# A change to a kernel

A Trainium2 kernel in Tile. Each change is traced through the code before it is run; then its result is given, and at the end why.

## The inputs

From the reference program:

~~~python
D_MODEL = 2048
BATCH = 1
SEQ = 256
DEPTH = 1
DEC_BATCH = 8
DEC_SEQ = 4
PAST_LEN = 2048
PAGE_SIZE = 128
D_CONV = D_MODEL // 2
N_CONV_GROUPS = 16
D_MLSTM = D_MODEL - D_CONV
N_HEADS = 4
HEAD_DIM = D_MLSTM // N_HEADS
CONV_K = 3
D_FF = 5632
CHUNK = 64
ALPHA = (2 * DEPTH) ** 0.25
BETA = (8 * DEPTH) ** -0.25
LN_EPS = 1e-5
IN_COLS = 3 * D_CONV + 4 * D_MLSTM + 2 * N_HEADS
kernel_name = "hymba_shortconv_mlstm_convffn_deepnorm_adaln_step"
_first_inputs = setup_inputs
_narrow_inputs = setup_inputs
~~~

The reference program's inputs, by name, type and shape:

~~~text
x_prompt: float32 [1, 256, 2048]
x_sample: float32 [8, 4, 2048]
c_prompt: float32 [1, 2048]
c_sample: float32 [8, 2048]
state_conv: float32 [1, 8, 2, 1024]
state_mlstm_C: float32 [1, 8, 4, 256, 256]
state_mlstm_n: float32 [1, 8, 4, 256]
state_mlstm_m: float32 [1, 8, 4]
state_ffn_conv: float32 [1, 8, 2, 5632]
w_ada: float32 [1, 2048, 12288]
b_ada: float32 [1, 12288]
w_in: float32 [1, 2048, 7176]
b_gate: float32 [1, 8]
w_conv: float32 [1, 3, 1024]
w_mh_norm: float32 [1, 1024]
w_out: float32 [1, 2048, 2048]
ln1_g: float32 [1, 2048]
ln1_b: float32 [1, 2048]
w_up: float32 [1, 2048, 11264]
w_ffn_conv: float32 [1, 3, 5632]
w_down: float32 [1, 5632, 2048]
ln2_g: float32 [1, 2048]
ln2_b: float32 [1, 2048]
~~~

## The kernel

This version passes the check below. Parts that the changes do not touch are left out, as marked.

~~~python
import numpy as np
import concourse.bass as bass
import concourse.tile as tile
import concourse.bacc as bacc
from concourse import mybir
from concourse.bass_utils import run_bass_kernel_spmd
F32 = mybir.dt.float32
F32R = mybir.dt.float32r
AF = mybir.ActivationFunctionType
ALU = mybir.AluOpType
P = 128
NP = 256
NB = 8
TS = 4
NS = NB * TS
N = NP + NS
KB = 16
H = 4
FT = 44
PARTS = [(0, 15), (15, 30), (30, 44)]
RAWB = 7
HALFB = 4
LOOK = 2
ALPHA = 2.0 ** 0.25
EPS = 1e-5
NEG = -1.0e30
HALO = NP + 2 + NB * (TS + 2)
SHIFT0 = 6
SQ_PAIRS = 16
GROUPS = [(0, 2), (2, 4), (4, 8), (8, 12), (12, 16)]
SC1, SH1, G1, SC2, SH2, G2 = range(6)
SHIFT_TILES = 11
LATE = 15
KOUT = 6
PREHI = 3
VAR_FILL = 99
U2_DVE = 2
SPLITS = (1, 3)
BIAS_AHEAD = 3
LN1_POOL = {1, 3, 5, 7, 9, 11, 13}
LN2_ROLES = "vgvvgvgvvgvgvvvd"
STORES = [(0,), (1, 2), (3, 4, 5), (6, 7, 8), (9, 10, 11), (12, 13, 14), (15,)]
RES0 = 8
RES1 = 12
G2_EARLY = 13
G2_WAIT = 8
C_FIRST = 4
C_LAST = 4
ADA_HEAD = 10
ADA_CONV = 14
AHEAD = [0, 1.5, 2, 2.5, 2.5]
SLAB = 86
Q0, K0, V0, O0 = 24, 32, 40, 48
HEAD = [("in", m) for m in range(Q0, Q0 + 24)] + [("in", 16 + c) for c in range(8)]
def plan():
    blocks = []
    def seg(lst):
        out = []
        for i in range(0, len(lst), 16):
            out.append(("w", len(blocks) // 16 + i // 16))
        blocks.extend(lst)
        return out
    def mix(a, b):
        out = []
        ia = 0
        for i, x in enumerate(b):
            while ia < len(a) and ia * len(b) <= i * len(a):
                out.append(a[ia])
                ia += 1
            out.append(x)
        return out + a[ia:]
    def ada(u):
        kb = {2: 4, 4: 2, 16: 1}[UNITS[u][2]]
        return [("a", u, kc * kb, kb) for kc in range(16 // kb)]
    def merge(w, a, pos):
        q = sorted([(i, 1, x) for i, x in enumerate(w)] + [(p, 0, x) for p, x in zip(pos, a)],
                   key=lambda t: t[:2])
        return [x for _, _, x in q]
    ng = len(GROUPS)
    w, starts = [], []
    for g, (ka, kb) in enumerate(GROUPS):
        starts.append(len(w))
        if g == ng - 1:
            w += seg([("gate", 0, k) for k in range(KB)])
        w += seg([(t[0], t[1], k) for t in HEAD for k in range(ka, kb)])
    a, pos = [], []
    at = 0.0
    for u in range(1, ng):
        part = ada(u)
        end = starts[u] - AHEAD[u]
        a += part
        pos += [at + (end - at) * (i + 1) / len(part) for i in range(len(part))]
        at = end
    rest = ada(ng) + ada(ng + 1) + ada(ng + 2)
    n = min(ADA_HEAD, len(rest))
    a += rest[:n]
    pos += [at + (len(w) - at) * (i + 1) / (n + 1) for i in range(n)]
    items = ada(0) + merge(w, a, pos)
    rest = rest[n:]
    w = []
    for c in range(8):
        for m in (16 + c, 8 + c, c):
            if ("in", m) not in HEAD:
                w += seg([("in", m, k) for k in range(KB)])
    cs = [("c", b) for b in range(NB)]
    pos = [C_FIRST + (len(w) - C_LAST - C_FIRST) * b / NB for b in range(NB)]
    n = ADA_CONV
    pos += [len(w) * (i + 0.7) / n for i in range(n)]
# ... lines 109 to 129 left out
UNITS = [("h", a, b - a) for a, b in GROUPS] + [("f", t, 16) for t in (G1, SC2, SH2, G2)]
ADA_ORDER = {SH1: 0, SC1: 1, G1: 2, SH2: 3, SC2: 4, G2: 5}
class Cols:
    def __init__(self):
        self.parts, self.off = [], {}
        self.n = 0
    def add(self, name, arr):
        arr = np.asarray(arr, np.float32).reshape(P, -1)
        self.off[name] = (self.n, self.n + arr.shape[1])
        self.parts.append(arr)
        self.n += arr.shape[1]
def feat(a):
    a = np.asarray(a)
    f = a.shape[-1] // P
    a = a.reshape(a.shape[:-1] + (f, P))
    return np.moveaxis(np.moveaxis(a, -1, 0), -1, 1)
def constants():
# ... lines 147 to 151 left out
    causal_s = np.tile(np.where(ok, 0.0, NEG).astype(np.float32), (H, 1))
# ... lines 153 to 164 left out
def body(tc, d, off, items, blocks):
    nc = tc.nc
    V, A, G, T = nc.vector, nc.scalar, nc.gpsimd, nc.tensor
    from contextlib import ExitStack
    ctx = ExitStack()
    with ctx:
        pers = ctx.enter_context(tc.tile_pool(name="pers", bufs=1))
        slab = ctx.enter_context(tc.tile_pool(name="slab", bufs=SLAB))
        rawp = ctx.enter_context(tc.tile_pool(name="raw", bufs=RAWB))
        hip = ctx.enter_context(tc.tile_pool(name="hi", bufs=HALFB))
        lop = ctx.enter_context(tc.tile_pool(name="lo", bufs=HALFB))
        halop = ctx.enter_context(tc.tile_pool(name="halo", bufs=3))
        accp = ctx.enter_context(tc.tile_pool(name="acc", bufs=3, space=bass.MemoryType.PSUM))
        adap = ctx.enter_context(tc.tile_pool(name="adap", bufs=1, space=bass.MemoryType.PSUM))
        misc = ctx.enter_context(tc.tile_pool(name="misc", bufs=4, space=bass.MemoryType.PSUM))
        ctx.enter_context(tc.manual_schedule())
        uid = [0]
        def nm(s):
            uid[0] += 1
            return f"{s}_{uid[0]}"
        def st(name, dt=F32):
            return slab.tile([P, N], dt, tag="t", name=nm(name))
        def mps(name, n=512):
            return misc.tile([P, n], F32, tag="m", name=nm(name))
        def aps(name):
            return accp.tile([P, N], F32, tag="acc", name=nm(name))
        def smp(ap):
            return ap[:, NP:N].rearrange("p (b t) -> p b t", t=TS)
        def bc_t(ap):
            return ap.unsqueeze(2).to_broadcast([P, NB, TS])
        small = pers.tile([P, off["_n"]], F32, name="small")
        def sm(name):
            a, b = off[name]
            return small[:, a:b]
        cut = off["_first"]
        xin = []
        xd = d["xT"]
        A.dma_start(out=small[:, 0:cut], in_=d["small"][:, 0:cut])
        for i, a in enumerate(range(0, KB, 3)):
            b = min(a + 3, KB)
            xt = (hip, lop)[i % 2].tile([P, b - a, N], F32, tag="w", name=nm("xin"))
            nc.sync.dma_start(out=xt, in_=xd[:, a:b])
            xin += [xt[:, j] for j in range(b - a)]
        pos = [0, 0]
        raws, halves = {}, {}
        emitted = [0, 0]
        live = [0]
# ... lines 212 to 217 left out
        for i, it in enumerate(items):
            if it[0] == "w":
                first_half[i] = len(hlist)
                hlist += [(i, 0), (i, 1)]
            if it[0] != "c":
                it_index[i] = c
                c += 1
        def load():
            while emitted[0] < len(items) and live[0] < RAWB:
                i = emitted[0]
                it = items[i]
                if i == 8:
                    nc.sync.dma_start(out=small[:, cut:], in_=d["small"][:, cut:])
                r = rawp.tile([P, 2048], F32, tag="r", name=nm("raw"))
                src = d["wst"][it_index[i]] if it[0] != "c" else d["cst"][it[1]]
                nc.sync.dma_start(out=r, in_=src)
                raws[i] = r
                live[0] += 1
                emitted[0] += 1
        def free():
            live[0] -= 1
            load()
        his = {}
        def split_hi(n):
            if n not in his:
                i, hf = hlist[n]
                his[n] = hip.tile([P, 1024], F32R, tag="w", name=nm("whi"))
                A.copy(his[n], raws[i][:, hf * 1024:(hf + 1) * 1024])
                return his[n]
            return his.pop(n)
        def split_to(n):
            while emitted[1] < min(n + 1, len(hlist)) and hlist[emitted[1]][0] < barrier[0]:
                i, hf = hlist[emitted[1]]
                if i not in raws:
                    return
                r = raws[i][:, hf * 1024:(hf + 1) * 1024]
                hi = split_hi(emitted[1])
                lo = lop.tile([P, 1024], F32R, tag="w", name=nm("wlo"))
                V.tensor_tensor(lo, r, hi.bitcast(F32), ALU.subtract)
                halves[emitted[1]] = (hi, lo)
                emitted[1] += 1
                if hf == 1:
                    raws.pop(i)
                    free()
        def side(gen):
            s = [0, gen, False]
            sides.append(s)
            return s
# ... lines 266 to 277 left out
        def drain(s):
            while not s[2]:
                try:
                    next(s[1])
                except StopIteration:
                    s[2] = True
                    sides.remove(s)
        csil = pers.tile([P, KB, 32], F32, name="csil")
        mod = pers.tile([P, 6, KB, 9], F32, name="mod")
        ones = pers.tile([P, P], F32, name="ones")
        badd = pers.tile([P, 6, KB], F32, name="badd")
# ... lines 289 to 293 left out
        def ada_item(it, r):
# ... lines 295 to 297 left out
            if k0 == 0:
                ada_ps[u] = adap.tile([P, 512], F32, tag="a", name=nm("adaps"))
# ... lines 300 to 306 left out
            if k0 + kn == 16:
                ada_done[u] = s = side(ada_finish(u))
                s[0] = next(s[1])
        def ada_finish(unit):
            kind, first, nb = UNITS[unit]
            n = P * nb // 2 if kind == "h" else 512
            ps = ada_ps.pop(unit)
            t = []
            for i in range(0, n, 256):
                s = st("adat")
                w = min(256, n - i)
                V.tensor_copy(s[:, 0:w], ps[:, i:i + w])
                t.append(s)
            yield 6
            nbs = n // P
            tp = mps("adatp")
            for b in range(nbs):
                T.transpose(tp[:, b * P:(b + 1) * P], t[b // 2][:, (b % 2) * P:(b % 2 + 1) * P], ident)
            for b in range(nbs):
                src = tp[:, b * P:(b + 1) * P].rearrange("p (s j) -> p s j", j=32)[:, :, 0:9]
                if kind == "h":
                    for ty in range(2):
                        sl = slice(first + b, first + b + nbs + 1, nbs)
                        V.tensor_tensor(mod[:, ty, sl, :], src[:, 2 * ty:2 * ty + 2, :],
                                        badd[:, ty, sl].unsqueeze(2).to_broadcast([P, 2, 9]), ALU.add)
                else:
                    sl = slice(b, 16, 4)
                    V.tensor_tensor(mod[:, first, sl, :], src,
                                    badd[:, first, sl].unsqueeze(2).to_broadcast([P, 4, 9]), ALU.add)
            if kind == "h":
                prev = None
                for k in range(first, first + nb):
                    uh = make_u(k)
                    if prev:
                        make_ulo(*prev)
                        if unit == 0:
                            split_to(0)
                    prev = (k, uh)
                    yield 2
                make_ulo(*prev)
        def upcoming():
            i = pos[0]
            while items[i][0] != "w":
                i += 1
            return first_half[i] + (pos[1] // 8 if i == pos[0] else 0)
        def take():
            i = pos[0]
            it = items[i]
            load()
            r = raws.pop(i)
            pos[0] += 1
            if it[0] == "a":
                ada_item(it, r)
                free()
            else:
                c_item(it[1], r)
        ahead = [True]
        def next_block():
            while items[pos[0]][0] != "w":
                take()
            i, b = pos
            n = first_half[i] + b // 8
            if b % 8 == 0:
                load()
                split_to(n + LOOK)
            if b % 8 == PREHI and ahead[0]:
                n3 = emitted[1]
                if n3 < len(hlist) and n3 not in his and hlist[n3][0] in raws:
                    split_hi(n3)
            hi, lo = halves[n]
            pos[1] += 1
            if b % 8 == 7:
                halves.pop(n)
            if b == 15:
                pos[0], pos[1] = i + 1, 0
            tick()
            b %= 8
            return hi[:, b * P:(b + 1) * P], lo[:, b * P:(b + 1) * P]
        def mm3(ps, w, u, start, stop):
            hi, lo = w
            uh, ul = u
            T.matmul(ps, hi, ul, start=start, stop=False)
            T.matmul(ps, lo, uh, start=False, stop=False)
            T.matmul(ps, hi, uh, start=False, stop=stop)
        def split(x, name):
            h = st(name + "h", F32R)
            lo = st(name + "l", F32R)
            A.copy(h, x)
            V.tensor_tensor(lo, x, h.bitcast(F32), ALU.subtract)
            return h, lo
        def modulate(dst, src, sc, sh, k):
            V.tensor_scalar(dst[:, 0:NP], src[:, 0:NP], mod[:, sc, k, 0:1], mod[:, sh, k, 0:1],
                            ALU.mult, ALU.add)
            V.tensor_tensor(smp(dst), smp(src), bc_t(mod[:, sc, k, 1:9]), ALU.mult)
            V.tensor_tensor(smp(dst), smp(dst), bc_t(mod[:, sh, k, 1:9]), ALU.add)
        def newton_steps(y, v, t):
            A.activation(y, v, AF.Ln)
            A.activation(y, y, AF.Exp, scale=-0.5)
            yield
            V.scalar_tensor_tensor(t, y, -0.5, y, ALU.mult, ALU.mult)
            yield
            V.tensor_tensor(t, t, v, ALU.mult)
            yield
            V.scalar_tensor_tensor(y, t, 1.5, y, ALU.add, ALU.mult)
            yield
        def newton(y, v, t):
            for _ in newton_steps(y, v, t):
                pass
        def rstd_of(var, name):
            rs = st(name)
            newton(rs, var, st(name + "t"))
            return rs
        A.activation(csil[:, :, 0:9], sm("cT").rearrange("p (k j) -> p k j", j=9), AF.Silu)
        load()
        A.preload_act_table_set("natural_log_exp_and_others")
        shift_ps = mps("shift0", N)
        for k in range(0, SHIFT0, 2):
            t = st("xsum")
            V.tensor_tensor(t, xin[k], xin[k + 1], ALU.add)
            T.matmul(shift_ps, ones, t, start=(k == 0), stop=(k == SHIFT0 - 2))
        shift = st("shift0")
        A.activation(shift, shift_ps, AF.Copy, scale=2048.0 / (P * SHIFT0))
        sq_ps = mps("sq0", N)
        mean_ps = mps("mean0", N)
        xh = []
        for k in range(KB):
            x = st("xc")
            V.tensor_tensor(x, xin[k], shift, ALU.subtract)
            q = st("sq")
            A.activation(q, x, AF.Square)
            xh.append(x)
            if k < SQ_PAIRS and k % 2 == 0:
                q_prev = q
            else:
                if k < SQ_PAIRS:
                    (V if k > 8 else G).tensor_tensor(q, q_prev, q, ALU.add)
                T.matmul(sq_ps, ones, q, start=(k == 1), stop=(k == KB - 1))
            if k >= SHIFT0 and (k - SHIFT0) % 2:
                t = st("xsum")
                G.tensor_tensor(t, xh[k - 1], xh[k], ALU.add)
                if k == KB - 3:
                    take()
                T.matmul(mean_ps, ones, t, start=(k == SHIFT0 + 1), stop=(k == KB - 1))
        shift = t = None
        V.tensor_copy(badd, sm("b_ada").rearrange("p (t k) -> p t k", k=KB))
        for t in (SC1, G1, SC2, G2):
            V.tensor_scalar(badd[:, t, :], badd[:, t, :], 1.0, None, ALU.add)
        d2 = st("d2")
        A.activation(d2, mean_ps, AF.Square)
        var = st("var0")
        V.scalar_tensor_tensor(var, sq_ps, EPS, d2, ALU.add, ALU.subtract)
        rstd0 = rstd_of(var, "rstd0")
        nb0 = st("nb0")
        V.scalar_tensor_tensor(nb0, mean_ps, -1.0, rstd0, ALU.mult, ALU.mult)
        while items[pos[0]][0] == "a":
            take()
        split_hi(0)
        for k in range(KB):
            E = G if k else V
            E.tensor_tensor(xh[k], xh[k], rstd0, ALU.mult)
            E.tensor_tensor(xh[k], xh[k], nb0, ALU.add)
        rstd0 = nb0 = d2 = var = None
        u = [None] * KB
        def make_u(k):
            modulate(xh[k], xh[k], SC1, SH1, k)
            uh = st("uh", F32R)
            A.copy(uh, xh[k])
            return uh
        def make_ulo(k, uh):
            ul = st("ul", F32R)
            V.tensor_tensor(ul, xh[k], uh.bitcast(F32), ALU.subtract)
            u[k] = (uh, ul)
            xh[k] = None
        part = {}
        S = {}
        qf, kf, vf = [], [], []
        def c_item(b, r):
            while "c" not in S:
                next(ml[1])
            S["c"](b, r)
        wc96 = pers.tile([P, H], F32, name="wc96")
        mnew = pers.tile([P, 9], F32, name="mnew")
        colS = pers.tile([P, 4], F32, name="colS")
        colP = pers.tile([P, 2, 100], F32, name="colP")
        ibc = pers.tile([P, H, 40], F32, name="ibc")
        wcm = pers.tile([P, NB, H], F32, name="wcm")
        mv = pers.tile([P, 9, 2], F32, name="mv")
        mvt = pers.tile([P, 9, 3], F32, name="mvt")
        stat = pers.tile([P, 6], F32, name="stat")
        sc4 = pers.tile([P, 9, 4], F32, name="sc4")
        nnew = pers.tile([P, NB, H, 2], F32, name="nnew")
        def smp4(ap):
            return ap[0:4, NP:N].rearrange("p (b t) -> p b t", t=TS)
        def scan(x, op, name):
            E = G if op == ALU.add else V
# ... lines 502 to 515 left out
        def mlstm(gp):
            R = st("R")
# ... lines 518 to 545 left out
            M = g
# ... lines 547 to 730 left out
        ident2 = pers.tile([P, 1], F32, name="one1")
# ... lines 732 to 757 left out
        def c_masked(b):
            S["km", b] = []
            for h in range(H):
                km = st("km", F32R)
                V.tensor_scalar(km[0:96, 0:256], S["k3"][h].bitcast(F32)[0:96, 0:256],
                                sm("ind96")[0:96, b:b + 1], None, ALU.mult)
                S["km", b].append(km)
# ... lines 765 to 768 left out
                ps = mps("cs")
# ... lines 770 to 781 left out
        def mlstm_end():
# ... lines 783 to 787 left out
            def norm(ht, i):
                V.tensor_scalar(ht[:, 0:256], ht[:, 0:256], mv[:, i, 0:1], mvt[:, i, 1:2],
                                ALU.subtract, ALU.mult)
# ... lines 791 to 798 left out
            for h in range(H):
# ... lines 800 to 802 left out
                for et in range(2):
                    ps = mps("hT", 256)
                    for tt in range(2):
                        T.transpose(ps[:, tt * P:(tt + 1) * P], hraw[h][tt][:, et * P:(et + 1) * P], ident)
# ... lines 807 to 814 left out
        for g, (ka, kb) in enumerate(GROUPS):
            while items[pos[0]][0] == "a":
                take()
            drain(ada_done[g])
            if g == len(GROUPS) - 1:
                gp = aps("gates")
                for k in range(KB):
                    mm3(gp, next_block(), u[k], k == 0, k == KB - 1)
                ml = side(mlstm(gp))
            for t in HEAD:
# ... lines 825 to 827 left out
                isk = K0 <= t[1] < K0 + 8
                scl = 1.0 / 16.0 if isk else 1.0
                if g == 0:
                    o = st("hp")
                    A.activation(o, ps, AF.Copy, scale=scl)
                    part[t[1]] = o
                else:
                    o = part[t[1]]
                    V.scalar_tensor_tensor(o, ps, scl, o, ALU.mult, ALU.add)
                if g == len(GROUPS) - 1 and t[1] == V0 + 7:
                    qf[:] = [part[Q0 + i] for i in range(8)]
                    kf[:] = [part[K0 + i] for i in range(8)]
                    vf[:] = [part[V0 + i] for i in range(8)]
        hcf = [part.get(16 + i) for i in range(8)]
        g1v, b1v = sm("ln1_g"), sm("ln1_b")
        gbm = pers.tile([P, 2], F32, name="gbm")
        tmp = pers.tile([P, 2, 8], F32, name="gbt")
        for j, v in enumerate((g1v, b1v)):
            V.tensor_tensor(tmp[:, j, 0:8], v[:, 0:8], v[:, 8:16], ALU.add)
            for n in (4, 2, 1):
# ... lines 848 to 850 left out
        def hviews(hal):
            return (hal[:, 2:2 + NP],
                    hal[:, NP + 2:HALO].rearrange("p (b x) -> p b x", x=TS + 2))
        def halo_state(hal, state):
            G.memset(hal[:, 0:2], 0.0)
            G.tensor_copy(hviews(hal)[1][:, :, 0:2], state)
        def conv3(hal, w, name):
            o = halop.tile([P, HALO], F32, tag="c", name=nm(name))
            n = HALO - 2
            V.tensor_scalar(o[:, 0:n], hal[:, 0:n], w[:, 0:1], None, ALU.mult)
            V.scalar_tensor_tensor(o[:, 0:n], hal[:, 1:n + 1], w[:, 1:2], o[:, 0:n], ALU.mult, ALU.add)
            V.scalar_tensor_tensor(o[:, 0:n], hal[:, 2:n + 2], w[:, 2:3], o[:, 0:n], ALU.mult, ALU.add)
            return o
        def conv_out(o):
            return o[:, 0:NP], o[:, NP + 2:HALO].rearrange("p (b x) -> p b x", x=TS + 2)[:, :, 0:TS]
        def keep_last(dst, hal):
            G.tensor_copy(dst[:, 0, :], hal[:, NP:NP + 2])
            G.tensor_copy(dst[:, 1:9, :], hviews(hal)[1][:, :, TS:TS + 2])
# ... lines 869 to 871 left out
        for c in range(8):
            hal = halop.tile([P, HALO], F32, tag="h", name=nm("hal"))
# ... lines 874 to 917 left out
        class TileNorm:
            def __init__(self, name, base, w=None):
                self.name = name
                self.base = base
                self.x = [None] * KB
                self.sum = None
                self.sq = None
                self.w = w
                self.wsum = None
            def centre(self, m):
# ... lines 928 to 938 left out
                return q
            def run(self):
                A.preload_act_table_set("natural_log_exp_and_others")
                yield 4
                ps = mps(self.name + "shift", N)
                T.matmul(ps, ones, self.sum, start=True, stop=True)
                self.sum = None
                self.shift = st(self.name + "shift")
                A.activation(self.shift, ps, AF.Copy, scale=2048.0 / (P * SHIFT_TILES))
                for m in range(SHIFT_TILES, KB):
                    G.tensor_tensor(self.base[m], self.base[m], self.shift, ALU.subtract)
                yield 4
                for m in range(SHIFT_TILES):
                    q = self.centre(m)
                    if self.sq is None:
                        self.sq = q
                    else:
                        G.tensor_tensor(self.sq, self.sq, q, ALU.add)
                    yield 3
                self.psA = mps(self.name + "A", N)
                self.psB = mps(self.name + "B", N)
                xs = None
                for m in range(SHIFT_TILES, KB):
                    while self.x[m] is None:
                        yield 1
                    q = self.centre(m)
                    if m < LATE:
                        G.tensor_tensor(self.sq, self.sq, q, ALU.add)
                        if xs is None:
                            xs = self.x[m]
                        else:
                            t = st(self.name + "xs")
                            G.tensor_tensor(t, xs, self.x[m], ALU.add)
                            xs = t
                        yield 2
                        continue
                    if m == KB - 1:
                        self.fill(1)
                    else:
                        yield 12 if xs is not None else 5
                    first = xs is not None or m == SHIFT_TILES
                    if first:
                        T.matmul(self.psB, ones, self.sq, start=True, stop=False)
                        self.sq = None
                        if xs is not None:
                            T.matmul(self.psA, ones, xs, start=True, stop=False)
                    T.matmul(self.psA, ones, self.x[m], start=(first and xs is None), stop=(m == KB - 1))
                    T.matmul(self.psB, ones, q, start=False, stop=(m == KB - 1))
                    xs = None
            def fill(self, n):
                for _ in range(n):
                    if pos[0] < len(items) and items[pos[0]][0] == "a":
                        take()
# ... lines 992 to 1002 left out
            def finish(self):
                d2 = st(self.name + "d2")
                A.activation(d2, self.psA, AF.Square)
                self.mean = st(self.name + "mean")
                A.copy(self.mean, self.psA)
                var = st(self.name + "var")
                V.scalar_tensor_tensor(var, self.psB, EPS, d2, ALU.add, ALU.subtract)
                if self.w is not None:
                    self.psW = mps(self.name + "W", N)
                    T.matmul(self.psW, ones, self.wsum, start=True, stop=True)
                    self.fill(G2_WAIT)
                self.rstd = st(self.name + "rstd")
                return newton_steps(self.rstd, var, st(self.name + "t"))
        class Plan:
            def __init__(self):
                self.ops = []
            def op(self, e, dur, fn, deps=(), wait=0.0, at=0.0, stage=0):
                self.ops.append((e, dur, fn, deps, wait, at, stage))
                return len(self.ops) - 1
            def run(self):
                free = {"v": 0.0, "g": 0.0}
                end, todo, out = {}, list(range(len(self.ops))), []
                while todo:
                    best = None
                    for i in todo:
                        e, dur, fn, deps, wait, at, stage = self.ops[i]
                        if all(x in end for x in deps):
                            t = max([free[e], at] + [end[x] + wait for x in deps])
                            c = (round(t, 3), -stage, i)
                            if best is None or c < best:
                                best = c
                    t, _, i = best
                    free[self.ops[i][0]] = end[i] = t + self.ops[i][1]
                    todo.remove(i)
                    out.append(i)
                for i in out:
                    self.ops[i][2]()
        def residual(dst, ps, g, m):
            V.scalar_tensor_tensor(dst[:, 0:NP], ps[:, 0:NP], mod[:, g, m, 0:1], dst[:, 0:NP],
                                   ALU.mult, ALU.add)
            t = halop.tile([P, NB, TS], F32, tag="rs", name=nm("rs"))
            V.tensor_tensor(t, smp(ps), bc_t(mod[:, g, m, 1:9]), ALU.mult)
            V.tensor_tensor(smp(dst), smp(dst), t, ALU.add)
        barrier[0] = max(i for i, it in enumerate(items) if it[0] == "w" and blocks[16 * it[1]][0] == "out") + 1
        ps = mps("gbm", 2)
        T.matmul(ps, ones, tmp[:, :, 0], start=True, stop=True)
        V.tensor_copy(gbm, ps)
        ngb = pers.tile([P, 1], F32, name="ngb")
        V.tensor_scalar(ngb, gbm[:, 0:1], -1.0, None, ALU.mult)
        bb1 = pers.tile([P, KB], F32, name="bb1")
        V.tensor_scalar(bb1, b1v, gbm[:, 1:2], None, ALU.subtract)
        ln1 = TileNorm("ln1", xa, g1v)
        for m in range(KB):
# ... lines 1056 to 1063 left out
        steps = ln1.finish()
        drain(ada_done[len(GROUPS) + 1])
        drain(ada_done[len(GROUPS) + 2])
        x1 = xa
        var_ps = mps("var1", N)
        rstd1, mean = ln1.rstd, ln1.mean
        wp = st("wp")
        done = []
        def scaled(E, k):
            E.tensor_tensor(x1[k], x1[k], rstd1, ALU.mult)
            q = st("sq1")
            A.activation(q, x1[k], AF.Square, bias=bb1[:, k:k + 1])
            T.matmul(var_ps, ones, q, start=(not done), stop=(len(done) == KB - 1))
            done.append(k)
            if len(done) % VAR_FILL == VAR_FILL - 1 and items[pos[0]][0] == "a" and len(done) < KB - 1:
                take()
        next(steps)
        pl = Plan()
        VC, GC, LAT = 0.37, 0.76, 0.13
        w = pl.op("v", VC, lambda: V.scalar_tensor_tensor(wp, mean, ngb, ln1.psW, ALU.mult, ALU.add), at=0.6)
        r = ()
        for i in range(3):
            r = (pl.op("v", VC, lambda: next(steps), deps=r, wait=LAT, at=0.9, stage=9),)
        pend = []
        for k in range(KB):
            e, E, c = ("g", G, GC) if k in LN1_POOL else ("v", V, VC)
            a = pl.op(e, c, lambda E=E, k=k: E.tensor_tensor(x1[k], x1[k], mean, ALU.subtract))
            b = pl.op("v", VC, lambda k=k: V.scalar_tensor_tensor(x1[k], x1[k], g1v[:, k:k + 1], wp,
                                                                  ALU.mult, ALU.subtract),
                      deps=(a, w), wait=LAT)
            pend.append((k, e, E, c, b))
        for k, e, E, c, b in pend:
            pl.op(e, c, lambda E=E, k=k: scaled(E, k), deps=(b,) + r, wait=LAT, stage=1)
        pl.run()
        ln1 = None
        barrier[0] = len(items)
        var = st("var1")
        V.tensor_scalar(var, var_ps, EPS, None, ALU.add)
        ahead[0] = True
        while items[pos[0]][0] == "a":
            take()
        rstd = rstd_of(var, "rstd1")
        def biased(k):
            A.activation(x1[k], x1[k], AF.Identity, bias=bb1[:, k:k + 1])
        for k in range(U2_DVE, U2_DVE + BIAS_AHEAD):
            biased(k)
        A.preload_act_table(AF.Silu)
        def conv_state(n):
            ja, jb = PARTS[n]
            t = st("sffn")
            nc.gpsimd.dma_start(out=t[:, 0:16 * (jb - ja)], in_=d["sffn"][:, 16 * ja:16 * jb])
            return t
# ... lines 1116 to 1133 left out
        def u2_lo(k):
            t, uh = hold.pop(k)
            ul = st("u2l", F32R)
            V.tensor_tensor(ul, t, uh.bitcast(F32), ALU.subtract)
            u2[k] = (uh, ul)
# ... lines 1139 to 1167 left out
        ln2 = TileNorm("ln2", x1)
        for pn, (ja, jb) in enumerate(PARTS):
# ... lines 1170 to 1174 left out
            def act_tile(j, pa):
                hal = halop.tile([P, HALO], F32, tag="h", name=nm("hal"))
# ... lines 1177 to 1184 left out
            def gate_tile(j, o, pg):
                op, os = conv_out(o)
                yt = st("y2")
                V.tensor_tensor(yt[:, 0:NP], pg[:, 0:NP], op, ALU.mult)
                V.tensor_tensor(smp(yt), smp(pg), os, ALU.mult)
                y2[j - ja] = split(yt, "y2")
# ... lines 1191 to 1228 left out
        steps = ln2.finish()
        g2v, b2v = sm("ln2_g"), sm("ln2_b")
        left = {grp: len(grp) for grp in STORES}
        bufs = {}
        def dest(k):
            for i, grp in enumerate(STORES):
                if k in grp:
                    if grp not in bufs:
                        bufs[grp] = (hip, lop)[i % 2].tile([P, len(grp), N], F32, tag="w", name=nm("yout"))
                    return bufs[grp][:, k - grp[0]]
        def out(k, how):
            g, b = g2v[:, k:k + 1], b2v[:, k:k + 1]
            if how == "g":
                G.tensor_tensor(x1[k], x1[k], ln2.rstd, ALU.mult)
                A.activation(dest(k), x1[k], AF.Identity, scale=g, bias=b)
            else:
                V.scalar_tensor_tensor(x1[k], x1[k], g, ln2.rstd, ALU.mult, ALU.mult)
                if how == "d":
                    V.tensor_scalar(dest(k), x1[k], b, None, ALU.add)
                else:
                    A.activation(dest(k), x1[k], AF.Identity, bias=b)
            for grp in STORES:
                if k in grp:
                    left[grp] -= 1
                    if not left[grp]:
                        nc.sync.dma_start(out=d["y_o"][:, grp[0]:grp[-1] + 1], in_=bufs[grp])
        next(steps)
        pl = Plan()
        r = ()
        for i in range(3):
            r = (pl.op("v", VC, lambda: next(steps), deps=r, wait=LAT, at=0.9, stage=9),)
        pend = []
        for k in range(KB):
            e, E, c = ("g", G, GC) if LN2_ROLES[k] == "g" else ("v", V, VC)
            pend.append((k, e, c, pl.op(e, c, lambda E=E, k=k: E.tensor_tensor(x1[k], x1[k], ln2.mean, ALU.subtract))))
        for k, e, c, a in pend:
            pl.op(e, c, lambda k=k: out(k, LN2_ROLES[k]), deps=(a,) + r, wait=LAT, stage=1)
        pl.run()
def pack_blocks(mats, lst):
    out = np.empty((len(lst), P, P), np.float32)
    by = {}
    for i, (name, m, k) in enumerate(lst):
        by.setdefault(name, []).append((i, m, k))
    for name, rows in by.items():
        w = mats[name]
        r = np.array(rows)
        w4 = w.reshape(w.shape[0] // P, P, w.shape[1] // P, P)
        out[r[:, 0]] = w4[r[:, 2], :, r[:, 1], :]
    return out.reshape(-1, 16, P, P).transpose(0, 2, 1, 3).reshape(-1, P, 2048)
def kernel(**inp):
# ... lines 1279 to 1288 left out
    def ada_part(u, k0, kn):
        kind, first, nb = UNITS[u]
        if kind == "h":
            w = np.stack([ada[k0:k0 + kn, :, ADA_ORDER[t], first:first + nb] for t in (SC1, SH1)], 2)
        else:
            w = ada[k0:k0 + kn, :, ADA_ORDER[first]]
        return w.reshape(kn, P, -1).transpose(1, 0, 2).reshape(P, 2048)
# ... lines 1296 to 1344 left out
    d = {k: nc.dram_tensor(k, v.shape, F32, kind="ExternalInput").ap() for k, v in ins.items()}
    for k, s in outs.items():
        d[k] = nc.dram_tensor(k, s, F32, kind="ExternalOutput").ap()
# ... lines 1348 to 1364 left out
    return tuple(np.ascontiguousarray(o) for o in out)
~~~

## The check

Each version is built for the chip and then run in the instruction-level simulator with its race detector on. The run must end, and the outputs must be finite and agree with the reference within bounds. A version can fail by a data race, a semaphore race, a deadlock, NaN or inf, wrong values, a read of memory that it has not written, or a refusal by the build. The simulator fills memory that was never written with NaN and refuses most reads of bytes that still belong to an earlier tile. Tile gives a tile its slot at its first write; tiles of one tag take their slots in the order in which the code first writes them, while other ready work may be reordered; a deadlock over slots is found when the kernel is built. The race detector takes semaphore waits and drains, with what follows from them, as order. Queue order serves between TensorE's matmuls and transposes, except in the row-tile case below; on another engine it does not order a compute instruction's write after an earlier compute instruction's read, whatever the distance. It also counts as data races, when nothing orders them, two engines on one PSUM bank and 32-partition quadrant, reads included; two matmuls from different row tiles of one tiling mode into one bank and quadrant; and two Pool instructions in which different Q7 cores both read or both write the same 16 partitions, the cores being counted from each operand's start partition. A wait on an engine's compute instruction covers its earlier compute instructions. Most reads of SBUF or PSUM bytes last written under another tensor's name are refused, padding included.

## Change 1, to the kernel above

~~~diff
--- before.py
+++ after.py
@@ -25,8 +25,6 @@
 EPS = 1e-5
 NEG = -1.0e30
 HALO = NP + 2 + NB * (TS + 2)
-SHIFT0 = 6
-SQ_PAIRS = 16
 GROUPS = [(0, 2), (2, 4), (4, 8), (8, 12), (12, 16)]
 SC1, SH1, G1, SC2, SH2, G2 = range(6)
 SHIFT_TILES = 11
@@ -49,6 +47,16 @@
 ADA_HEAD = 10
 ADA_CONV = 14
 AHEAD = [0, 1.5, 2, 2.5, 2.5]
+AT0 = 1.0
+POS = {1:[1.5,2.5,2.6,3.5]}
+EARLY = 2
+LOOK_EARLY = 1
+TREE0 = 4
+ARRIVE = (3.8, 5.6, 6.8, 8.0, 9.3, 9.7)
+SHIFT_AT = 6.4
+BADD_AT = 4.5
+TAKE0 = 12.7
+CENTRE_ON = "v"
 SLAB = 86
 Q0, K0, V0, O0 = 24, 32, 40, 48
 HEAD = [("in", m) for m in range(Q0, Q0 + 24)] + [("in", 16 + c) for c in range(8)]
@@ -84,12 +92,12 @@
             w += seg([("gate", 0, k) for k in range(KB)])
         w += seg([(t[0], t[1], k) for t in HEAD for k in range(ka, kb)])
     a, pos = [], []
-    at = 0.0
+    at = AT0
     for u in range(1, ng):
         part = ada(u)
         end = starts[u] - AHEAD[u]
         a += part
-        pos += [at + (end - at) * (i + 1) / len(part) for i in range(len(part))]
+        pos += POS.get(u) or [at + (end - at) * (i + 1) / len(part) for i in range(len(part))]
         at = end
     rest = ada(ng) + ada(ng + 1) + ada(ng + 2)
     n = min(ADA_HEAD, len(rest))
@@ -360,7 +368,6 @@
                 free()
             else:
                 c_item(it[1], r)
-        ahead = [True]
         def next_block():
             while items[pos[0]][0] != "w":
                 take()
@@ -368,8 +375,8 @@
             n = first_half[i] + b // 8
             if b % 8 == 0:
                 load()
-                split_to(n + LOOK)
-            if b % 8 == PREHI and ahead[0]:
+                split_to(n + (LOOK if n >= EARLY else LOOK_EARLY))
+            if b % 8 == PREHI and n >= EARLY:
                 n3 = emitted[1]
                 if n3 < len(hlist) and n3 not in his and hlist[n3][0] in raws:
                     split_hi(n3)
@@ -416,41 +423,102 @@
             rs = st(name)
             newton(rs, var, st(name + "t"))
             return rs
+        class Plan:
+            def __init__(self):
+                self.ops = []
+            def op(self, e, dur, fn, deps=(), wait=0.0, at=0.0, stage=0):
+                self.ops.append((e, dur, fn, deps, wait, at, stage))
+                return len(self.ops) - 1
+            def run(self):
+                free = {"v": 0.0, "g": 0.0, "p": 0.0}
+                end, todo, out = {}, list(range(len(self.ops))), []
+                while todo:
+                    best = None
+                    for i in todo:
+                        es, dur, fn, deps, wait, at, stage = self.ops[i]
+                        if not all(x in end for x in deps):
+                            continue
+                        ready = max([at] + [end[x] + wait for x in deps])
+                        for e in es:
+                            t = max(free[e], ready)
+                            d = dur * (2 if es == "vg" and e == "g" else 1)
+                            c = (round(t, 3), -stage, i, d, e)
+                            if es == "vg" and e == "g" and t + d > max(free["v"], ready) + dur:
+                                continue
+                            if best is None or c < best:
+                                best = c
+                    t, _, i, d, e = best
+                    free[e] = end[i] = t + d
+                    todo.remove(i)
+                    out.append((i, e))
+                for i, e in out:
+                    self.ops[i][2]({"v": V, "g": G, "p": T}[e])
+        VC, GC, LAT = 0.37, 0.76, 0.13
         A.activation(csil[:, :, 0:9], sm("cT").rearrange("p (k j) -> p k j", j=9), AF.Silu)
         load()
+        shift_ps = mps("shift0", N)
+        xs01 = st("xsum")
+        V.tensor_tensor(xs01, xin[0], xin[1], ALU.add)
+        T.matmul(shift_ps, ones, xs01, start=True, stop=True)
+        shift, nshift = st("shift0"), st("nshift0")
+        A.activation(shift, shift_ps, AF.Copy, scale=2048.0 / (2 * P))
+        A.activation(nshift, shift_ps, AF.Copy, scale=-16.0 * 2048.0 / (2 * P))
         A.preload_act_table_set("natural_log_exp_and_others")
-        shift_ps = mps("shift0", N)
-        for k in range(0, SHIFT0, 2):
-            t = st("xsum")
-            V.tensor_tensor(t, xin[k], xin[k + 1], ALU.add)
-            T.matmul(shift_ps, ones, t, start=(k == 0), stop=(k == SHIFT0 - 2))
-        shift = st("shift0")
-        A.activation(shift, shift_ps, AF.Copy, scale=2048.0 / (P * SHIFT0))
         sq_ps = mps("sq0", N)
         mean_ps = mps("mean0", N)
-        xh = []
-        for k in range(KB):
-            x = st("xc")
-            V.tensor_tensor(x, xin[k], shift, ALU.subtract)
-            q = st("sq")
-            A.activation(q, x, AF.Square)
-            xh.append(x)
-            if k < SQ_PAIRS and k % 2 == 0:
-                q_prev = q
+        T.matmul(mean_ps, ones, nshift, start=True, stop=False)
+        xh = [st("xc") for _ in range(KB)]
+        sq, xs = [None] * KB, list(xin)
+        xs[0] = xs01
+        count = {"q": 0, "x": 0}
+        def centre0(E, k):
+            E.tensor_tensor(xh[k], xin[k], shift, ALU.subtract)
+            sq[k] = st("sq")
+            A.activation(sq[k], xh[k], AF.Square)
+        def add0(E, kind, a, b, last):
+            if kind == "q":
+                E.tensor_tensor(sq[a], sq[a], sq[b], ALU.add)
+                t = sq[a]
+                sq[b] = None
             else:
-                if k < SQ_PAIRS:
-                    (V if k > 8 else G).tensor_tensor(q, q_prev, q, ALU.add)
-                T.matmul(sq_ps, ones, q, start=(k == 1), stop=(k == KB - 1))
-            if k >= SHIFT0 and (k - SHIFT0) % 2:
                 t = st("xsum")
-                G.tensor_tensor(t, xh[k - 1], xh[k], ALU.add)
-                if k == KB - 3:
-                    take()
-                T.matmul(mean_ps, ones, t, start=(k == SHIFT0 + 1), stop=(k == KB - 1))
-        shift = t = None
-        V.tensor_copy(badd, sm("b_ada").rearrange("p (t k) -> p t k", k=KB))
-        for t in (SC1, G1, SC2, G2):
-            V.tensor_scalar(badd[:, t, :], badd[:, t, :], 1.0, None, ALU.add)
+                E.tensor_tensor(t, xs[a], xs[b], ALU.add)
+                xs[a], xs[b] = t, None
+            if last:
+                n = KB // TREE0
+                count[kind] += 1
+                T.matmul(sq_ps if kind == "q" else mean_ps, ones, t, start=(kind == "q" and count[kind] == 1),
+                         stop=(count[kind] == n))
+        def bias0(E):
+            V.tensor_copy(badd, sm("b_ada").rearrange("p (t k) -> p t k", k=KB))
+            for t in (SC1, G1, SC2, G2):
+                V.tensor_scalar(badd[:, t, :], badd[:, t, :], 1.0, None, ALU.add)
+        pl = Plan()
+        came = [ARRIVE[k // 3] for k in range(KB)]
+        pl.op("v", 0.4, bias0, at=BADD_AT)
+        for n in range(3):
+            pl.op("p", 1.2, lambda E: take(), at=TAKE0 + 2.9 * n)
+        cs = [pl.op(CENTRE_ON, VC, lambda E, k=k: centre0(E, k), at=max(came[k], SHIFT_AT), stage=2) for k in range(KB)]
+        for a in range(0, KB, TREE0):
+            for kind in "xq":
+                ids = {}
+                step = 1
+                while step < TREE0:
+                    for b in range(a, a + TREE0, 2 * step):
+                        if kind == "x" and step == 1 and b == 0:
+                            ids[b] = ()
+                            continue
+                        if step == 1:
+                            dep = (cs[b], cs[b + 1]) if kind == "q" else ()
+                        else:
+                            dep = tuple(ids[b]) + tuple(ids[b + step])
+                        ids[b] = (pl.op("vg", VC, lambda E, kind=kind, b=b, c=b + step, l=2 * step == TREE0:
+                                        add0(E, kind, b, c, l), deps=dep,
+                                        wait=(0.6 if kind == "q" and step == 1 else LAT), at=came[b + step],
+                                        stage=1 if kind == "q" else 0),)
+                    step *= 2
+        pl.run()
+        shift = nshift = t = xs = xs01 = None
         d2 = st("d2")
         A.activation(d2, mean_ps, AF.Square)
         var = st("var0")
@@ -1013,30 +1081,6 @@
                     self.fill(G2_WAIT)
                 self.rstd = st(self.name + "rstd")
                 return newton_steps(self.rstd, var, st(self.name + "t"))
-        class Plan:
-            def __init__(self):
-                self.ops = []
-            def op(self, e, dur, fn, deps=(), wait=0.0, at=0.0, stage=0):
-                self.ops.append((e, dur, fn, deps, wait, at, stage))
-                return len(self.ops) - 1
-            def run(self):
-                free = {"v": 0.0, "g": 0.0}
-                end, todo, out = {}, list(range(len(self.ops))), []
-                while todo:
-                    best = None
-                    for i in todo:
-                        e, dur, fn, deps, wait, at, stage = self.ops[i]
-                        if all(x in end for x in deps):
-                            t = max([free[e], at] + [end[x] + wait for x in deps])
-                            c = (round(t, 3), -stage, i)
-                            if best is None or c < best:
-                                best = c
-                    t, _, i = best
-                    free[self.ops[i][0]] = end[i] = t + self.ops[i][1]
-                    todo.remove(i)
-                    out.append(i)
-                for i in out:
-                    self.ops[i][2]()
         def residual(dst, ps, g, m):
             V.scalar_tensor_tensor(dst[:, 0:NP], ps[:, 0:NP], mod[:, g, m, 0:1], dst[:, 0:NP],
                                    ALU.mult, ALU.add)
@@ -1079,27 +1123,25 @@
                 take()
         next(steps)
         pl = Plan()
-        VC, GC, LAT = 0.37, 0.76, 0.13
-        w = pl.op("v", VC, lambda: V.scalar_tensor_tensor(wp, mean, ngb, ln1.psW, ALU.mult, ALU.add), at=0.6)
+        w = pl.op("v", VC, lambda E: V.scalar_tensor_tensor(wp, mean, ngb, ln1.psW, ALU.mult, ALU.add), at=0.6)
         r = ()
         for i in range(3):
-            r = (pl.op("v", VC, lambda: next(steps), deps=r, wait=LAT, at=0.9, stage=9),)
+            r = (pl.op("v", VC, lambda E: next(steps), deps=r, wait=LAT, at=0.9, stage=9),)
         pend = []
         for k in range(KB):
-            e, E, c = ("g", G, GC) if k in LN1_POOL else ("v", V, VC)
-            a = pl.op(e, c, lambda E=E, k=k: E.tensor_tensor(x1[k], x1[k], mean, ALU.subtract))
-            b = pl.op("v", VC, lambda k=k: V.scalar_tensor_tensor(x1[k], x1[k], g1v[:, k:k + 1], wp,
+            e, c = ("g", GC) if k in LN1_POOL else ("v", VC)
+            a = pl.op(e, c, lambda E, k=k: E.tensor_tensor(x1[k], x1[k], mean, ALU.subtract))
+            b = pl.op("v", VC, lambda E, k=k: V.scalar_tensor_tensor(x1[k], x1[k], g1v[:, k:k + 1], wp,
                                                                   ALU.mult, ALU.subtract),
                       deps=(a, w), wait=LAT)
-            pend.append((k, e, E, c, b))
-        for k, e, E, c, b in pend:
-            pl.op(e, c, lambda E=E, k=k: scaled(E, k), deps=(b,) + r, wait=LAT, stage=1)
+            pend.append((k, e, c, b))
+        for k, e, c, b in pend:
+            pl.op(e, c, lambda E, k=k: scaled(E, k), deps=(b,) + r, wait=LAT, stage=1)
         pl.run()
         ln1 = None
         barrier[0] = len(items)
         var = st("var1")
         V.tensor_scalar(var, var_ps, EPS, None, ALU.add)
-        ahead[0] = True
         while items[pos[0]][0] == "a":
             take()
         rstd = rstd_of(var, "rstd1")
@@ -1256,13 +1298,13 @@
         pl = Plan()
         r = ()
         for i in range(3):
-            r = (pl.op("v", VC, lambda: next(steps), deps=r, wait=LAT, at=0.9, stage=9),)
+            r = (pl.op("v", VC, lambda E: next(steps), deps=r, wait=LAT, at=0.9, stage=9),)
         pend = []
         for k in range(KB):
-            e, E, c = ("g", G, GC) if LN2_ROLES[k] == "g" else ("v", V, VC)
-            pend.append((k, e, c, pl.op(e, c, lambda E=E, k=k: E.tensor_tensor(x1[k], x1[k], ln2.mean, ALU.subtract))))
+            e, c = ("g", GC) if LN2_ROLES[k] == "g" else ("v", VC)
+            pend.append((k, e, c, pl.op(e, c, lambda E, k=k: E.tensor_tensor(x1[k], x1[k], ln2.mean, ALU.subtract))))
         for k, e, c, a in pend:
-            pl.op(e, c, lambda k=k: out(k, LN2_ROLES[k]), deps=(a,) + r, wait=LAT, stage=1)
+            pl.op(e, c, lambda E, k=k: out(k, LN2_ROLES[k]), deps=(a,) + r, wait=LAT, stage=1)
         pl.run()
 def pack_blocks(mats, lst):
     out = np.empty((len(lst), P, P), np.float32)
~~~

### Trace

1. The hunks, in order.
 - Constants: `SHIFT0` and `SQ_PAIRS` go. `AT0`, `POS`, `EARLY`, `LOOK_EARLY`, `TREE0`, `ARRIVE` and others come in.
 - `plan()`: the positions of the ada items among the weight items start at `AT0`, and for unit 1 come from `POS`. This touches the item order, the `raw` tag "r" and the `adap` tag "a".
 - `next_block`: look-ahead becomes 1 for the first two halves; PREHI is gated by `n >= EARLY`. Tags "w" of `hi` and `lo`.
 - `Plan` moves up, takes engine sets "v", "g", "vg", "p", and passes the engine to each function.
 - First norm: shift from tiles 0 and 1, a `nshift` seed matmul into `mean_ps`, trees of four, three `take()` calls inside the plan, `bias0`. Slab tag "t", `misc` tag "m".
 - The old `Plan` is removed; the ln1 and ln2 lambdas take `E`.

2. The first norm's values. `ones` is filled in lines left out; the old scale `2048.0 / (P * SHIFT0)` implies 1/2048. `shift` is then the mean over 2 tiles × 128 features. `nshift` is −16·shift, and the matmul sums 128 equal rows over 2048, giving −shift. Adding the raw sum over 2048 gives mean − shift, which is what `mean_ps` held before. The numbers agree.

3. Is the accumulation order right? `T.matmul(mean_ps, ones, nshift, start=True, stop=False)` is issued before the plan. The x trees use `start=False`, and stop comes at count 4 = 16/4. For a = 0, `ids[0] = ()` and `xs[0] = xs01`; then 2+3, then 0+2. For a = 4: 4+5, 6+7, 4+6. For a = 12: 12+13, 14+15, 12+14. `sq_ps` starts at count 1 and stops at 4. The two tiles are separate misc banks, so one start does not clear the other's bits.

4. Could `sq[a]` be read before it is written? The q op at step 1 has deps `(cs[b], cs[b + 1])`, and `Plan.run` emits an op only after its deps are in `end`. `centre0` therefore traces first. The in-place add after the Square write is an ordinary tracked dependency. `xh` tiles are named early but take slots at first write. The slab holds about 3 + 16 + 16 + some xsums, under 86. `shift_ps`, `sq_ps` and `mean_ps` use three of four misc banks. All operands of G are SBUF tiles, as Pool requires.

5. Three `take()` calls in the plan. `ada(0)` has `kb = {2: 4}` = 4, so 4 items; three are taken in the plan and the fourth by `while items[pos[0]][0] == "a"`. Thus `ada_done[0]` is still set after the norm. The p ops touch `adap`, `raw` and, through `load()` at item 8, the rest of `small`, plus what the partly omitted `ada_item` does.

6. Now the item order, with real positions. `len(HEAD)` = 24 + 8 = 32. Group 0 has 2 k's: 64 blocks = 4 w items, so `starts[1]` = 4. Group 1 is also 4 items, so `starts[2]` = 8. Group 2 is 128 blocks = 8 items, so `starts[3]` = 16.
 Unit 1 has nb = 2, kb = 4, 4 items. `POS[1]` gives 1.5, 2.5, 2.6, 3.5; its length matches.
 `end = starts[u] - AHEAD[u]` is 4 − 1.5 = 2.5, and `at = end` still sets 2.5 after unit 1, although unit 1 now runs to 3.5.

7. Unit 2 has nb = 4, kb = 2, 8 items, end = 8 − 2 = 6. Positions are 2.5 + 3.5·(i+1)/8: 2.9375, 3.375, 3.8125, and so on to 6. Does `merge` keep unit order? It sorts by `t[:2]`, position and flag only. The sequence is:
 w0, w1, a1.0 (1.5), w2, a1.1 (2.5), a1.2 (2.6), a2.0 (2.9375), w3, a2.1 (3.375), a1.3 (3.5), a2.2 (3.8125), w4.
 Unit 2's first two items precede unit 1's last. In the earlier version unit 1 ended at 2.5, before 2.9375, so the units did not interleave.

8. Does that interleaving matter? `ada_item` does `if k0 == 0: ada_ps[u] = adap.tile([P, 512], F32, tag="a", ...)`, and `adap` has `bufs=1` in PSUM. 512 fp32 is one 2 KiB bank. The PSUM pools are 3 + 1 + 4 = 8 banks, so the chip has no spare one, matching the eight banks per partition that the Trainium skill's PSUM page states.
 At a2.0, unit 2's tile asks for the only slot. Unit 1's tile owns it: items k0 = 0, 4, 8 have been accumulated, k0 = 12 is still to come. Its readers come later still: `if k0 + kn == 16` starts `ada_finish(1)`, whose `V.tensor_copy(s[:, 0:w], ps[:, i:i + w])` reads that tile after a1.3.

9. Could the unit 2 write be put off until unit 1 is done? The accumulating lines 300 to 306 are left out, but each item carries its own raw tile `r`, and `take()` calls `free()` directly after `ada_item(it, r)`, so the item's use of `r` is traced there. `items` is walked strictly by `pos[0]`, and `tc.manual_schedule()` keeps the written order. The first write of tile 2 therefore sits on TensorE before unit 1's last matmul. It waits for tile 1's release; the release waits for the copy; the copy waits for a1.3's matmul, behind the waiting one. This is a cycle.

10. Could a forced drain break the cycle? `drain(ada_done[g])` runs at g = 1, after w3 is used up and the a items before w4 have been taken. `ada_done[1]` does not exist before a1.3, so no side can release tile 1 earlier. Group 0's own tile is finished by `drain(ada_done[0])`, so it plays no part.

11. Remaining places. Look-ahead: at n = 0, `split_to(1)`, and at n = 1, `split_to(2)`; `halves[n]` is always present when used. Removing `ahead` loses nothing, since it was True in the printed lines. The ln1 and ln2 lambdas all accept `E`; single-letter engine strings iterate as one engine, with the old cost. For "v" and "g" ops the timing rule is unchanged.

12. Weighing: the norm's rewrite holds up in arithmetic and order. The fault is the unchanged `at = end` beside `POS[1]` ending at 3.5. It puts two ada accumulations on a one-slot PSUM tag at once. It is certain on every schedule and would be met when slots are assigned in the build. The only unseen element is the exact matmul lines in `ada_item`. The forecast is a slot deadlock.

Verdict before the run: it deadlocks (chance of passing: 5 in 100).

### Result

The version deadlocked.

~~~text
DeadlockException: Deadlock detected!
Tile adaps_153_708 (needed by I-709, InstMatmult from kernel.py::313) is waiting for a slot of tag 'a' of pool 'adap' (bufs=1); all of that tag's slots are held by adaps_128_571.
Tile raw_154_717 (needed by I-718, InstDMACopy from kernel.py::241) is waiting for a slot of tag 'r' of pool 'raw' (bufs=7); all of that tag's slots are held by raw_105_485, raw_118_531, raw_129_588, raw_141_632, raw_151_688, raw_152_706, raw_73_329.
If the tiles on a line above must be live at the same time, raise bufs= for their tag or give some of them another tag.
  line 1390, in kernel: with tile.TileContext(nc) as tc:
~~~

## Trying a fix

Steps 7 to 9 found this: unit 2's `adaps_153_708` waits for the one `adap` slot held by unit 1's `adaps_128_571`; the seven-slot `raw` wait follows. A repair that keeps `POS` and leaves both units on the one `adap` slot must start unit 2 after unit 1's real last position, 3.5.

~~~diff
--- before.py
+++ after.py
@@ -99,5 +99,5 @@
         a += part
         pos += POS.get(u) or [at + (end - at) * (i + 1) / len(part) for i in range(len(part))]
-        at = end
+        at = pos[-1]
     rest = ada(ng) + ada(ng + 1) + ada(ng + 2)
     n = min(ADA_HEAD, len(rest))
~~~

Unit 2 now runs from 3.8125 to 6.0, after the item at 3.5, whose `next(s[1])` traces the evacuating copy first. Later units keep their positions. At most four ada items stand between w5 and w6, so six raw tiles fit in seven. Unit 1 still ends before w4 and its drain. The remaining risk is a fault hidden behind the deadlock: the slab's peak, or the rewritten first norm. Neither looks likely. Chance of passing: 83 in 100.

The patched version passed the check.

The run confirms that `at = pos[-1]` removes the cycle; the patched version was not run on a chip. The patch cures the fault for the check and keeps `POS`. Unit 2 gives up its early start: 2.9375 becomes 3.8125, with steps of 0.3125 instead of 0.4375. Ending `POS[1]` below 2.9375 would also keep the units apart. The pass covers all hunks together and proves none of them alone.

## Why change 1 failed

The deciding rule comes from `bufs=1` and `if k0 == 0`, with the written order that `tc.manual_schedule()` keeps: one slot serves one accumulation, whose last matmul must be written before the next accumulation's first matmul, and whose evacuating copy must not wait behind that matmul. Before the change this held because `at = end` carried exactly the position at which the unit's last item stood, 2.5 for unit 1, so unit 2 could only begin later, at 2.9375.

On a chip. The build stops while the instructions are being ordered, so no program exists and nothing reaches a chip.

The trace in hindsight. The trace's forecast was right. Steps 6 to 8 decided it, by computing the merged order and setting it against `bufs=1`; step 9 closed the cycle. Recounted: `starts` 4, 8, 16; unit 2 positions 2.9375, 3.375, 3.8125; eight PSUM banks.

Step 9 rested on left-out matmul lines of `ada_item` and on the builder keeping written order under `tc.manual_schedule()`; the message supports the first, naming an `InstMatmult` as the waiter. Step 11's remark on `ahead` covers printed lines only. The sound findings on the first norm in steps 2 to 5 mostly concern values and races, which were never tested because the failing build ended before any simulation. The patched version leaves those lines as they are and passed, so its run bears them out, though only together with the other hunks. The trace did not foresee the `raw` line of the message.

To carry over. When hand-set positions replace computed ones for accumulations that share a one-slot PSUM tag, merge the lists by hand and check that each unit's last item comes before the next unit's first, including where the carried `at` still uses the old end.
